# A change to a kernel

A Trainium2 kernel in raw Bass. Each change is traced through the code before it is run; then its result is given, and at the end why.

## The inputs

From the reference program:

~~~python
D_MODEL = 1024
BATCH = 1
SEQ = 256
DEPTH = 1
N_MIXERS = 4
RMS_EPS = 1e-6
N_MOD = 6
SB_HEADS = 16
SB_HEAD_DIM = D_MODEL // SB_HEADS
SB_QBLOCK = 128
GLA_HEADS = 4
GLA_DK = D_MODEL // (2 * GLA_HEADS)
GLA_DV = D_MODEL // GLA_HEADS
GLA_GATE_RANK = 16
GLA_GATE_TAU = 16.0
GLA_CHUNK = 64
GLA_IN = 2 * GLA_HEADS * GLA_DK + 2 * GLA_HEADS * GLA_DV + GLA_GATE_RANK
CONV_WIDTH = 3
DIL_PATTERNS = ((128, 1), (512, 4), (2048, 16))
DIL_GROUPS = len(DIL_PATTERNS)
DIL_HEADS = 8
DIL_HEAD_DIM = 64
DIL_QBLOCK = 128
MOE_GROUPS = 4
MOE_PER_GROUP = 8
MOE_EXPERTS = MOE_GROUPS * MOE_PER_GROUP
MOE_TOPK = 2
MOE_D_FF = D_MODEL // 2
MOE_BLOCK = 128
N_SB = (DEPTH + 3) // N_MIXERS
N_GLA = (DEPTH + 2) // N_MIXERS
N_CONV = (DEPTH + 1) // N_MIXERS
N_DIL = DEPTH // N_MIXERS
DEPTH_2 = 2
HEAD_DIM = 64
Q_BLOCK = 128
NEG_INF = -1e30
A_HEADS = 8
A_LATENT = 256
IDX_HEADS = 8
IDX_DIM = 64
TOPK_MAX = 256
B_HEADS = 4
C_HEADS = 16
REL_BUCKETS = 32
REL_MAX_DIST = 128
PEER_HEADS = 8
def setup_inputs(seed=0):
    out = dict(first_inputs(seed))
    for name, value in second_inputs(seed + 1).items():
        if name != "x":
            out[name + "_2"] = value
    return out
def setup_inputs(seed=0):
    import zlib
    import numpy as np
    out = dict(_drawn_inputs(seed))
    spreads = {}
    factors = {'ada_b': 3.432,
     'norm_g': 3.775,
     'moe_b_grp': 8.0,
     'moe_b_exp': 8.0,
     'norm_mix_2': 5.2,
     'norm_ffn_2': 4.685,
     'norm_final_2': 2.81,
     'a_kv_norm_2': 8.0,
     'b_subln_2': 8.0}
    for name, (base, spread) in spreads.items():
        noise = np.random.default_rng([zlib.crc32(name.encode()), seed]).standard_normal(out[name].shape)
        drawn = base * np.exp(spread * noise) if base else spread * noise
        out[name] = __import__('jax').numpy.asarray(drawn.astype(out[name].dtype))
    for name, factor in factors.items():
        out[name] = (out[name] * factor).astype(out[name].dtype)
    return out
~~~

## The kernel

This version passes the check below. Parts that the changes do not touch are left out, as marked.

~~~python
import math
from contextlib import ExitStack
import concourse.bass as bass
# ... lines 4 to 9 stand in the diff
ACT = mybir.ActivationFunctionType
AX_X = mybir.AxisListType.X
P = 128
D = 1024
KC = D // P
T = 256
NT = T // P
HALF = D // 2
EPS = 1e-6
NEG = -1e30
LOWEST = -3.0e38
TAKEN = -3.3e38
HEAD = 64
MAPS = 16
SCALE = HEAD ** -0.5
MAPW = 3 * P
IDX_HEADS = 8
DSA_TOP = 64
DSA_HEADS = 8
DIFF_HEADS = 4
# ... lines 30 to 36 left out
SLOTS = 64
PEER_HEADS = 8
PEER_K = 16
NKEYS = 128
PEER_EXPERTS = NKEYS * NKEYS
RING = 8
BODY = 32
def rel_bucket_ranges():
    exact = REL_BUCKETS // 2
    bucket = []
    for d in range(T):
        if d < exact:
            bucket.append(d)
        else:
            bucket.append(min(REL_BUCKETS - 1, exact + int(math.log(d / exact) / math.log(128 / exact) * exact)))
    return [(b, bucket.index(b), T - 1 - bucket[::-1].index(b)) for b in sorted(set(bucket))]
def two_block_kernel(nc, I, out):
    with ExitStack() as ctx:
        def sb(name, shape, dt=F32):
            return ctx.enter_context(nc.sbuf_tensor("sb_" + name, shape, dt))
        def sem(name):
            return ctx.enter_context(nc.semaphore(name))
        ps = ctx.enter_context(nc.psum_tensor("psum", [P, 8, HALF], F32))
        rel_rows_d = nc.dram_tensor("rel_rows_d", [REL_HEADS, P, MAPW], F32).ap()
        x = sb("x", [P, NT, D])
        row = sb("row", [P, D])
        ident = sb("ident", [P, P])
        iota = sb("iota", [P, P])
        iota_16 = sb("iota_16", [P, PEER_K], BF16)
        ones = sb("ones", [P, P])
        zeros = sb("zeros", [P, P])
        neg_ones = sb("neg_ones", [P, P])
        neg_tri = sb("neg_tri", [P, P])
        before = sb("before", [P, P])
        causal_add = sb("causal_add", [P, MAPW])
        token_sel = sb("token_sel", [P, BODY], BF16)
        vec_cols = sb("vec_cols", [P, 2, 112])
        mod_cols = sb("mod_cols", [P, 3, 6, KC])
        c_silu = sb("c_silu", [P, 2 * KC])
        a_cols = sb("a_cols", [P, KC])
        ssq = sb("ssq", [P, 2, NT])
        var = sb("var", [P, NT])
        std = sb("std", [P, NT])
        rstd = sb("rstd", [P, NT])
        small = sb("small", [P, 256])
        peer_neg_i = sb("peer_neg_i", [P, T])
        peer_neg_j = sb("peer_neg_j", [P, T])
        peer_g = sb("peer_g", [P, T])
# ... lines 85 to 91 stand in the diff
            assert at + words <= AREA, (at, shape)
            v = area[:, at:at + words]
            if dt != F32:
                v = v.bitcast(dt)
            if len(shape) == 2:
                v = v.rearrange("p (a b) -> p a b", b=shape[1])
# ... lines 98 to 103 stand in the diff
        qkT = view(16384, MAPS, T)
        v_tok = view(20480, NT, D)
        oT = view(22528, KC, T)
        AT = 24576
        vec_raw = view(2048, 2, P)
        THIRD = 2 * D
        PIECES = 9 * KC
        EARLY = 6 * KC
        ADA_AT = 28416
        ada_acc = {"mix1": [view(ADA_AT + THIRD * i, THIRD) for i in range(2)]}
        ada_ring = {"mix1": [view(ADA_AT + THIRD * (2 + i), THIRD) for i in range(6)]}
        def ada_stage(n):
            return ("mix1", n) if n < EARLY else ("even", n - EARLY)
        consts_made = sem("consts_made")
        vec_loaded = sem("vec_loaded")
        x_loaded = sem("x_loaded")
        x_done = sem("x_done")
        row_loaded = sem("row_loaded")
        ada_loaded = [sem(f"ada_loaded{i}") for i in range(6)]
# ... lines 123 to 146 left out
        def named(name):
            if name not in sems:
                sems[name] = sem(name)
            return sems[name]
# ... lines 151 to 167 left out
        def sb_groups():
            w = I["sb_w_in"][0]
            for g in range(4):
                group("mix1", w[:, g * HALF:(g + 1) * HALF], "F", hT, qkT[:, 4 * g:4 * g + 4, :], SCALE if g < 2 else 1.0)
            for g in range(2):
                group("mix1", w[:, (4 + g) * HALF:(5 + g) * HALF], "T", hT, v_tok[:, :, g * HALF:(g + 1) * HALF])
            for g in range(2):
                group("mix1", I["sb_w_out"][0][:, g * HALF:(g + 1) * HALF], "T", oT, g, by="residual")
        def even_groups():
# ... lines 177 to 188 left out
            for g in range(2):
                group("even", I["even_w_out_2"][0][:, g * HALF:(g + 1) * HALF], "T", oT, g, by="residual")
        def odd_groups():
            w = I["odd_w_in_2"][0]
            group("odd", w[:, 3072:3088], "C", hT, None, by="dve")
            for g in range(4):
                group("odd", w[:, g * HALF:(g + 1) * HALF], "F", hT, qkT[:, 4 * g:4 * g + 4, :], SCALE if g < 2 else 1.0)
            for g in range(2):
                group("odd", w[:, (4 + g) * HALF:(5 + g) * HALF], "T", hT, v_tok[:, :, g * HALF:(g + 1) * HALF])
            for g in range(2):
                group("odd", I["odd_w_out_2"][0][:, g * HALF:(g + 1) * HALF], "T", oT, g, by="residual")
        def peer_groups(layer):
            w = I["peer_w_q_2"][layer]
            for g in range(4):
                group(f"peer{layer}", w[:, g * HALF:(g + 1) * HALF], "F", hT, qkT[:, 4 * g:4 * g + 4, :])
# ... lines 204 to 217 left out
        h_tok = view(2048, NT, D)
        moe_at = ((24576, 24576 + 4096, 24576 + 8192), (36864, 36864 + 4096, 16384))
        moe_w = [[view(moe_at[b][i], (KC, KC, FF // P)[i], (FF, FF, D)[i]) for i in range(3)] for b in range(2)]
# ... lines 221 to 256 left out
        y_e = [view(M + 5888 + 512 * b, HALF) for b in range(2)]
# ... lines 258 to 260 left out
        def overflow(eng, one_pass):
            eng.wait_ge(named("passes_known"), 1)
            n = eng.value_load(passes[0:1, 0:1], min_val=1, max_val=T // SLOTS)
            with eng.If(n > 1):
                with eng.Fori(1, n) as p:
# ... lines 266 to 288 left out
        LAM_INIT = 0.8 - 0.6 * math.exp(0.0)
        C_HEADS = MAPS
        f_logit = view(AT + T, T)
        f_abs = view(AT + 2 * T, T)
        f_log = view(AT + 3 * T, T)
        neg_ident = view(AT + 4 * T, C_HEADS)
        forget_col = view(AT + 4 * T + C_HEADS, 1)
        SOFTMAX = {"even": [], "odd": []}
        for m in range(MAPS):
            if m < DSA_HEADS:
                SOFTMAX["even"].append(dict(m=m, kind="head", n=m, turn=m, av=MAPS + m))
            else:
                hb = (m - DSA_HEADS) // 2
                SOFTMAX["even"].append(dict(m=m, kind="second" if m % 2 else "first", n=m, turn=DSA_HEADS + hb, hb=hb))
            SOFTMAX["odd"].append(dict(m=m, kind="head", n=MAPS + m, turn=DSA_HEADS + DIFF_HEADS + m, av=MAPS + DSA_HEADS + m))
        def both_tiles(t, nt):
            return t[:, 0:P] if nt == 0 else t[:, P:MAPW]
        def wait_read(eng, d):
            if d["kind"] == "head":
                eng.wait_ge(av_done, d["av"] + 1)
            else:
                eng.wait_ge(named("diff_av"), d["hb"] + 1)
        C_WORDS = NKEYS * T
# ... lines 312 to 325 stand in the diff
        part_mid = view(UV + D, NT, D, dt=BF16)
        part_lo = view(UV + 2 * D, NT, D, dt=BF16)
        part_rest = view(UV + 3 * D, NT, D)
        K = 20480
        HP = 2 * PEER_HEADS
        GQ = HP // 4
        GH = GQ // 2
        key_top = view(K, NT * HP, PEER_K)
        key_at = view(K + 512, NT * HP, PEER_K, dt=U32)
        key_num = view(K + 1024, NT * HP, PEER_K, dt=BF16)
        key_left = view(K + 1536, GQ, NKEYS)
        cand = view(K + 2560, GH, PEER_K * PEER_K)
        cand_left = view(K + 3584, GH, PEER_K * PEER_K)
        key_score = view(K + 10240, HP, NKEYS)
        best = view(K + 6144, NT * PEER_HEADS, PEER_K)
        best_at = view(K + 6400, NT * PEER_HEADS, PEER_K, dt=U32)
        GK = GH * PEER_K
        best_hi = view(K + 6656, GK, dt=U32)
        best_lo = view(K + 6784, GK, dt=U32)
        best_row = view(K + 6912, GK, dt=BF16)
        best_col = view(K + 7040, GK, dt=BF16)
        match = [view(K + 7168 + GK * PEER_K * i, GK, PEER_K, dt=BF16) for i in range(2)]
        pick_i = view(K + 9216, NT, P)
        pick_j = view(K + 9472, NT, P)
        gate = view(K + 9728, NT * PEER_HEADS, PEER_K)
        gate_sum = view(K + 9984, NT * PEER_HEADS)
        peer_num = small[:, P:2 * P]
        dots = small[:, 0:BODY]
        gelu = small[:, BODY:2 * BODY]
        coef = small[:, 2 * BODY:3 * BODY]
        idx_ring = [small[:, 3 * BODY + 8 * s:3 * BODY + 8 * s + 8].bitcast(U32) for s in range(2)]
# ... lines 357 to 362 stand in the diff
        ADA = [(I["ada_w"][0], 0), (I["ada_w_2"][0], KC), (I["ada_w_2"][1], KC)]
        BIAS_AT = [(0, 64), (1, 0), (1, 48)]
        st_abs = [view(AT + MAPW * i, MAPW) for i in range(2)]
        st_exp = [view(AT + MAPW * (2 + i), MAPW) for i in range(2)]
        st_ln = [view(AT + MAPW * (4 + i), MAPW) for i in range(2)]
        st_keep = [view(AT + MAPW * (6 + i), MAPW) for i in range(2)]
        st_a = [view(AT + MAPW * (8 + i), MAPW) for i in range(2)]
        RB = AREA - REL_HEADS * MAPW - 4 * HEAD - 3
        rel_maps = view(RB, REL_HEADS, MAPW)
        lam_vec = view(RB + REL_HEADS * MAPW, 4, HEAD)
        kv_gain = view(RB + REL_HEADS * MAPW + 4 * HEAD, LATENT // P)
        subln_raw = view(RB + REL_HEADS * MAPW + 4 * HEAD + 2, 1)
        rel_heads, rel_near, rel_far = small[:, 0:REL_BUCKETS], peer_neg_i, peer_neg_j
        def map_q(m):
            lo = HEAD * (m % 2)
            return qkT[lo:lo + HEAD, m // 2, :], qkT[lo:lo + HEAD, MAPS // 2 + m // 2, :]
        def diag_blocks(t):
            return t.rearrange("p (b c) -> p b c", c=P)[:, 0:3:2, :]
        ROW_TURN = {"mix1": 1, "moe": 2, "even": 3, "peer0": 4, "odd": 5, "peer1": 6}
# ... lines 382 to 384 left out
        def _(sp):
            def load_row(stage, vector):
                sp.wait_ge(x_done, x_updates(stage))
                sp.dma_start(row[:, :], vector.rearrange("(a n) -> a n", a=1).broadcast_to([P, D])).then_inc(row_loaded, 16)
# ... lines 389 to 405 left out
            def load_group(n, g, first):
# ... lines 407 to 410 left out
                cols = g["w"].shape[1]
                nk = g["w"].shape[0] // P
# ... lines 413 to 424 left out
            for vector, half, at in VECS:
                rows = vector.shape[0] // P
                sp.dma_start(vec_raw[at:at + rows, half, :], vector.rearrange("(k p) -> k p", p=P)).then_inc(vec_loaded, 16)
# ... lines 428 to 438 left out
            def load_expert(e, b, part):
                for i, w in ((0, I["moe_w_gate"]), (1, I["moe_w_up"]), (2, I["moe_w_down"])):
                    if part == i // 2:
                        src = w[0, bass.ds(e, 1)].rearrange("e (k p) f -> p (e k) f", p=P)
                        sp.dma_start(moe_w[b][i], src).then_inc(named(("gu_loaded", "down_loaded")[part] + str(b)), 16)
            def load_pass(p):
                with sp.Fori(1, PAIRS) as i:
# ... lines 446 to 480 left out
            rows = rel_rows_d.tensor
            sp.dma_start(rel_maps[:, :, P:MAPW], bass.AP(rows, P - 1, [[MAPW - 1, P], [P * MAPW, REL_HEADS], [1, T]])
                         ).then_inc(named("rel_loaded"), 16)
            sp.dma_start(rel_maps[:, :, 0:P], bass.AP(rows, 2 * P - 1, [[MAPW - 1, P], [P * MAPW, REL_HEADS], [1, P]])
                         ).then_inc(named("rel_loaded"), 16)
            load_mixer("even", EARLY, [0, 0, 3, 1, 1, 1, 1, 1, 1, 0, 15])
            def peer(stage):
                L = layer_of(stage)
                sp.wait_ge(x_done, x_updates(stage))
                sp.dma_start(keys_raw[:, :, :], I["peer_sub_keys_2"][L].rearrange("a n d -> n a d")).then_inc(named("keys_loaded"), 16)
                load_stage(stage)
                sp.wait_ge(named("parts_made"), L + 1)
                for q in range(8):
                    lo = 32 * (q % 4)
                    for n, part in enumerate((part_hi, part_mid, part_lo)):
                        sp.dma_start(h_parts[32 * n:32 * n + 32, q, :], part[lo:lo + 32, q // 4, :]).then_inc(named("h_parts_loaded"), 16)
                sp.wait_ge(named("dots_done"), RING + T * (L + 1))
                v = I["peer_v_2"][L].rearrange("(i j) d -> j i d", j=NKEYS)
                def load_v(c, s):
                    sp.dma_start(v_rows[s], v[:, bass.ds(c * VI, VI), :]).then_inc(named(f"v_loaded{s}"), 16)
                for s in range(2):
# ... lines 502 to 508 stand in the diff
            sp.dma_start(forget_col[0:C_HEADS, :], I["odd_b_forget_2"][0].rearrange("(h a) -> h a", a=1)).then_inc(named("forget_loaded"), 16)
            load_stage("odd")
            peer("peer1")
            load_row("all", I["norm_final_2"])
            sp.wait_ge(named("rel_stored"), 32)
            sp.wait_ge(x_done, x_updates("all") + 1)
            sp.dma_start(out[0].rearrange("(t p) d -> p t d", p=P), x[:, :, :]).then_inc(stored, 16)
            sp.wait_ge(stored, 16)
        @block.gpsimd
        def _(pool):
            step = stepper(pool, pool_step)
            step(pool.memset(ident[:, :], 0.0))
            step(pool.affine_select(out=ident[:, :], in_=ident[:, :], compare_op=ALU.not_equal, fill=1.0,
                                    base=0, pattern=[[-1, P]], channel_multiplier=1))
            pool.sem_inc(ident_made, 1)
            step(pool.memset(ones[:, :], 1.0))
            step(pool.memset(neg_ones[:, :], -1.0))
            step(pool.memset(zeros[:, :], 0.0))
            step(pool.memset(causal_add[:, :], 0.0))
# ... lines 528 to 541 left out
            pool.sem_inc(consts_made, 1)
# ... lines 543 to 547 left out
            pool.sem_inc(named("rel_made"), 1)
# ... lines 549 to 556 left out
            def peer(stage):
# ... lines 558 to 561 left out
                pool.sem_inc(named("h_parts_cleared"), 1)
                pool.wait_ge(named("h_parts_loaded"), 24 * 16 * (L + 1))
                for t in range(NT):
                    pool.wait_ge(named("experts_made"), NT * L + t + 1)
                    with pool.Fori(t * BODIES // NT, (t + 1) * BODIES // NT) as g:
                        for b in range(BODY // RING):
                            at = g * BODY + b * RING
                            pool.tensor_copy(idx_ring[b % 2], peer_e[:, bass.ds(at, RING)]).then_inc(named("idx_copied"), 1)
                            pool.wait_ge(named("idx_copied"), g * (BODY // RING) + (L * T // RING + b + 1))
                            for s in range(RING):
                                pool.wait_ge(named("dots_done"), at + (L * T + s + 1))
                                pool.sem_inc(named("gathers_begun"), 1)
                                pool.indirect_dma_start(u_rows[s], None, u, bass.IndirectOffsetOnAxis(ap=idx_ring[b % 2][:, s:s + 1], axis=0)
# ... lines 575 to 578 left out
        def _(act):
            step = stepper(act, act_step)
            def roots(stage):
                n = x_updates(stage)
                for i in range(2):
# ... lines 584 to 587 left out
                    if X_PARTS[stage] == "halves":
                        cols = slice(i * HALF, (i + 1) * HALF)
# ... lines 590 to 596 left out
            def norm(stage):
# ... lines 598 to 600 left out
                act.activation(xn[:, 1, :], x[:, 1, :], ACT.Copy, scale=rstd[:, 1:2]).then_inc(xn_done[1], 1)
                act.wait_ge(named("a_cols_made"), n + 1)
                for half in range(2):
                    act.wait_ge(xt_done, 4 * n + half + 3)
                    for j in range(4):
                        k = 4 * half + j
                        last = act.activation(hT[:, k, P:T], ps[:, 2 + half, j * P:(j + 1) * P], ACT.Identity,
                                              bias=mod_cols[:, a, v, k:k + 1], scale=a_cols[:, k:k + 1])
                    last.then_inc(hT_done, 1)
            def take(n, g):
# ... lines 611 to 614 left out
                cols = g["w"].shape[1]
                if g["kind"] == "F":
                    src = ps[:, b:b + 2, :].rearrange("p b (f t) -> p (b f) t", t=T)
                    act.activation(g["dst"], src, ACT.Copy, scale=g["scale"]).then_inc(proj_out, 1)
                elif g["kind"] == "T":
                    act.activation(g["dst"], ps[:, b:b + 2, 0:cols], ACT.Copy, scale=g["scale"]).then_inc(proj_out, 1)
                else:
                    step(act.activation(kidx[:, :], ps[:, b, 0:T], ACT.Copy))
                    act.activation(widx[:, :, :], ps[:, b + 1, 0:16].rearrange("p (t h) -> p t h", t=NT), ACT.Copy,
                                   scale=IDX_HEADS ** -0.5).then_inc(proj_out, 1)
            def take_av(h, n):
                act.wait_ge(av_done, n + 1)
                lo = HEAD * (h % 2)
                act.activation(oT[lo:lo + HEAD, h // 2, :], ps[lo:lo + HEAD, 6, 0:T],
                               ACT.Copy).then_inc(av_out, 1)
            def take_row(stage, bank):
                act.wait_ge(named("row_made"), ROW_TURN[stage])
                act.activation(row[:, :], ps[:, bank:bank + 2, :].rearrange("p b n -> p (b n)"), ACT.Copy).then_inc(row_loaded, 16)
            act.wait_ge(named("vec_turned"), 1)
            act.activation(c_silu[:, :], ps[:, 5, 0:2 * KC], ACT.Silu).then_inc(c_ready, 1)
            act.activation(vec_cols[:, 0, :], ps[:, 5, 0:112], ACT.Copy)
            act.activation(vec_cols[:, 1, 0:96], ps[:, 5, P:P + 96], ACT.Copy).then_inc(named("vec_ready"), 1)
# ... lines 637 to 659 left out
            def moe_pass(p):
                def take_xe(j, buf):
                    act.wait_ge(named("xe_psum"), p * SENT + j + 1)
                    act.activation(xe[buf].rearrange("p k s -> p (k s)"), ps[:, 4:6, :].rearrange("p b n -> p (b n)"),
                                   ACT.Copy).then_inc(named("xe_ready"), 1)
                take_xe(0, 0)
                with act.Fori(0, PAIRS // 2) as i:
                    for h in range(2):
# ... lines 668 to 672 left out
                        for b in range(2):
                            act.wait_ge(named("y_done"), p * EXPERTS + 4 * i + (2 * h + b + 1))
                            act.activation(y_e[b], ps[:, 6 + b, :], ACT.Copy).then_inc(named("y_ready"), 1)
            norm("moe")
            take_row("moe", 6)
            for b in range(4):
                act.wait_ge(named("ht_psum"), b + 1)
                act.activation(h_tok[:, b // 2, (b % 2) * HALF:(b % 2 + 1) * HALF], ps[:, b, :],
                               ACT.Copy).then_inc(named("h_tok_ready"), 1)
            act.sem_inc(named("y_ready"), 2)
# ... lines 683 to 693 left out
            def softmax_attention(stage):
# ... lines 695 to 707 left out
                def take_turned(d, before_last):
# ... lines 709 to 711 left out
                    act.activation(sm_pT[d["turn"] % 2], ps[:, d["turn"] % 2, 0:MAPW], ACT.Copy).then_inc(named("turned_out"), 1)
# ... lines 713 to 754 left out
            def peer(stage):
# ... lines 756 to 758 left out
                for b in range(4):
                    act.wait_ge(named("ht_psum"), 4 * (L + 1) + b + 1)
                    act.activation(h_tok[:, b // 2, (b % 2) * HALF:(b % 2 + 1) * HALF], ps[:, b, :],
                                   ACT.Copy).then_inc(named("h_tok_ready"), 1)
                act.wait_ge(named("keys_psum"), L + 1)
                act.activation(keysT.rearrange("p a n -> p (a n)"), ps[:, 4, 0:2 * P], ACT.Copy).then_inc(named("keysT_ready"), 1)
                def copy_keys(i):
                    act.wait_ge(named("key_scored"), 4 * L + i + 1)
                    act.activation(key_score[:, GQ * i:GQ * (i + 1), :].rearrange("p q n -> p (q n)"), ps[:, 6 + i % 2, :],
                                   ACT.Copy).then_inc(named("keys_copied"), 1)
# ... lines 769 to 778 left out
                def take_coef(g, m):
                    act.wait_ge(named("spread_done"), g * SUB + (2 + L * T // 4 + m + 1))
                    act.sem_inc(named("coef_begun"), 1)
                    act.activation(coef_all[:, bass.ds(g * BODY + 4 * m, 4), :], ps[:, 4 + m % 2, :].rearrange("p (t i) -> p t i", i=P),
                                   ACT.Copy).then_inc(named("coef_out"), 1)
                def key_hots(g, m):
                    n = g * SUB + (L * T // 4 + m + 1)
                    act.wait_ge(named("spread_done"), n)
                    act.sem_inc(named("hots_begun"), 1)
                    for j in range(8):
                        key = (peer_neg_i, peer_neg_j)[j // 4]
                        last = act.activation(hots[m % 2][:, j, :], iota[:, :], ACT.Abs,
                                              bias=key[:, bass.ds(g * BODY + 4 * m + j % 4, 1)])
                    last.then_inc(named("hots_apart"), 1)
                    act.wait_ge(named("hots_apart"), n)
                    act.activation(hots[m % 2], hots[m % 2], ACT.Relu, scale=-1.0, bias=1.0).then_inc(named("hots_made"), 1)
                def coefs_of_body(g, first=False):
                    for b in range(BODY // RING):
                        for m in (2 * b - 3, 2 * b - 2):
                            if m >= 0 or not first:
                                take_coef(g, m)
                        act.wait_ge(named("dots_done"), g * BODY + (RING + L * T + (b + 1) * RING))
                        cols = slice(b * RING, (b + 1) * RING)
                        act.activation(gelu[:, cols], dots[:, cols], ACT.Gelu_apprx_tanh).then_inc(named("gelu_done"), 1)
                        for m in range(2 * b, 2 * b + 2):
                            key_hots(g, m)
                coefs_of_body(0, first=True)
                coefs_of_body(1)
                exp_gates(1)
                with act.Fori(2, BODIES) as g:
# ... lines 809 to 826 stand in the diff
            take_row("odd", 4)
            act.wait_ge(named("f_made"), 1)
            step(act.activation(f_abs[0:C_HEADS, :], f_logit[0:C_HEADS, :], ACT.Abs))
            step(act.activation(f_log[0:C_HEADS, :], f_abs[0:C_HEADS, :], ACT.Exp, scale=-1.0))
            act.activation(f_log[0:C_HEADS, :], f_log[0:C_HEADS, :], ACT.Ln, bias=1.0).then_inc(named("f_log_done"), 1)
            for n, g in groups_of("odd"):
                take(n, g)
            softmax_attention("odd")
            peer("peer1")
            roots("all")
        @block.tensor
        def _(pe):
            def project(n, g):
                pe.wait_ge(w_loaded[n % 3], w_turns(n))
                if n >= 2:
                    pe.wait_ge(proj_out, n - 1)
                w = wring[n % 3]
                nk = g["w"].shape[0] // P
                cols = g["w"].shape[1]
# ... lines 846 to 869 left out
            def transpose_norm(stage):
                n = NORM[stage][0]
                for b in range(4):
                    t, half = b // 2, b % 2
                    pe.wait_ge(xn_done[t], n + 1)
                    for k in range(4):
                        last = pe.transpose(ps[:, b, k * P:(k + 1) * P], xn[:, t, (4 * half + k) * P:(4 * half + k + 1) * P],
# ... lines 877 to 879 left out
            def values(h, n, pT):
# ... lines 881 to 884 left out
                pe.matmul(o, v_tok[:, 0, h * HEAD:(h + 1) * HEAD], pT[:, 0:T], start=True, stop=False, skip_group_check=True)
                pe.matmul(ps[lo:lo + HEAD, 6, P:T], v_tok[:, 1, h * HEAD:(h + 1) * HEAD], pT[:, T:MAPW],
                          start=False, stop=True, skip_group_check=True).then_inc(av_done, 1)
# ... lines 888 to 917 left out
            def stick_scores(h):
# ... lines 919 to 922 left out
                pe.matmul(z[:, 0:T], k[:, 0:P], q, start=True, stop=False, skip_group_check=True)
                pe.matmul(z[:, T:MAPW], k[:, P:T], q[:, P:T], start=False, stop=True,
                          skip_group_check=True).then_inc(score_done, 1)
            def stick_sums(h):
# ... lines 927 to 929 left out
                pe.matmul(z[:, 0:T], neg_tri[:, :], keep[:, 0:T], start=False, stop=False, skip_group_check=True)
                pe.matmul(z[:, P:T], neg_ones[:, :], keep[:, T:MAPW], start=False, stop=False, skip_group_check=True)
                pe.matmul(z[:, T:MAPW], neg_tri[:, :], keep[:, T:MAPW], start=False, stop=True,
                          skip_group_check=True).then_inc(named("stick_sum"), 1)
# ... lines 934 to 949 left out
            def moe_pass(p):
# ... lines 951 to 960 left out
                def gate_up(i, h, b):
# ... lines 962 to 964 left out
                    for m in range(2):
                        for k in range(KC):
                            for half in range(2):
                                last = pe.matmul(ps[SLOTS * half:SLOTS * (half + 1), 6 + b, m * FF // 2:(m + 1) * FF // 2],
                                                 xe[h][:, k, SLOTS * b:SLOTS * (b + 1)],
                                                 moe_w[b][m][:, k, half * FF // 2:(half + 1) * FF // 2],
                                                 start=(k == 0), stop=(k == KC - 1), skip_group_check=True)
# ... lines 972 to 982 left out
                def down(i, h, b):
                    pe.wait_ge(named(f"down_loaded{b}"), p * (PAIRS * 16) + 32 * i + 16 * (h + 1))
                    pe.wait_ge(named("operands_out"), with_pass + 4 * i + (2 * h + b + 2))
                    for f in range(FF // P):
                        for half in range(2):
                            last = pe.matmul(ps[SLOTS * half:SLOTS * (half + 1), 6 + b, :],
                                             turned[b][:, f % 2, SLOTS * (f // 2):SLOTS * (f // 2 + 1)],
                                             moe_w[b][2][:, f, half * HALF:(half + 1) * HALF],
                                             start=(f == 0), stop=(f == FF // P - 1), skip_group_check=True)
                    last.then_inc(named("y_done"), 1)
                def combine(b, ready):
                    pe.wait_ge(named("y_ready"), ready)
                    for t in range(NT):
                        for half in range(2):
                            rows = slice(SLOTS * half, SLOTS * (half + 1))
                            last = pe.matmul(ps[:, 2 * t + half, :], turned[b][rows, 2 + t, :], y_e[b][rows, :],
                                             start=False, stop=True, skip_group_check=True)
                    last.then_inc(named("comb_done"), 1)
                dispatch(0, first=True)
                with pe.Fori(0, PAIRS // 2) as i:
# ... lines 1003 to 1030 left out
            for b in range(4):
                pe.matmul(ps[:, b, :], zeros[:, :], x[:, 0, 0:HALF], start=True, stop=False, skip_group_check=True)
# ... lines 1033 to 1042 left out
            pe.matmul(ps[:, 0, :], zeros[:, :], x[:, 0, 0:HALF], start=False, stop=True,
                      skip_group_check=True).then_inc(named("moe_combined"), 1)
            def softmax_attention(stage):
                maps = SOFTMAX[stage]
                def scores(i):
# ... lines 1048 to 1053 left out
                    pe.matmul(z[:, 0:P], q[:, 0:P], k[:, 0:P], start=True, stop=False, skip_group_check=True)
                    last = pe.matmul(z[:, P:MAPW], q[:, P:T], k[:, 0:T], start=False, stop=not forget, skip_group_check=True)
                    if forget:
                        pick = neg_ident[0:C_HEADS, d["m"]:d["m"] + 1].broadcast_to([C_HEADS, P])
                        pe.matmul(z[:, 0:P], pick, f_cum[0:C_HEADS, 0:P], start=False, stop=False, skip_group_check=True)
                        last = pe.matmul(z[:, P:MAPW], pick, f_cum[0:C_HEADS, :], start=False, stop=True, skip_group_check=True)
# ... lines 1060 to 1068 left out
                def weigh(d):
# ... lines 1070 to 1076 left out
                    pe.matmul(o, v[:, 0, :], pT[:, 0:T], start=True, stop=False, skip_group_check=True)
                    pe.matmul(o[:, P:T], v[:, 1, :], pT[:, T:MAPW], start=False, stop=True,
                              skip_group_check=True).then_inc(named("diff_av"), 1)
# ... lines 1080 to 1101 left out
            def idx_scores(h):
# ... lines 1103 to 1107 left out
                pe.matmul(z[:, 0:P], q[:, 0:P], k[:, 0:P], start=True, stop=False, skip_group_check=True)
                pe.matmul(z[:, P:MAPW], q[:, P:T], k[:, 0:T], start=False, stop=True, skip_group_check=True).then_inc(score_done, 1)
# ... lines 1110 to 1124 left out
            for half in range(2):
                last = pe.matmul(ps[:, 4 + half, :], ones[:, :], diff_sq[:, 2 * half:2 * half + 2, :].rearrange("p h t -> p (h t)"),
# ... lines 1127 to 1132 left out
            def peer(stage):
# ... lines 1134 to 1181 left out
                def rows_of_body(g, first=False):
                    for i in range(BODY):
                        b, s = i // RING, i % RING
                        pe.wait_ge(named("dots_done"), g * BODY + (L * T + i + RING - 1))
                        for half in range(2):
                            last = pe.matmul(ps[:, 2 * (i % 2) + half, :], token_sel[:, i:i + 1].broadcast_to([P, P]),
                                             h_parts[:, bass.ds(g, 1), half * HALF:(half + 1) * HALF].rearrange("p g n -> p (g n)"),
                                             start=True, stop=True)
                        last.then_inc(named("row_spread"), 1)
                        m = {1: 2 * b - 3, 5: 2 * b - 2}.get(s)
                        if m is not None and (m >= 0 or not first):
                            spread(g, m)
                rows_of_body(0, first=True)
                with pe.Fori(1, 3) as g:
                    rows_of_body(g)
                turn_picks(1)
                with pe.Fori(3, BODIES) as g:
                    rows_of_body(g)
                for m in range(SUB - 3, SUB):
                    spread(BODIES - 1, m)
                pe.wait_ge(named("dots_done"), RING + T * (L + 1))
                for b in range(4):
# ... lines 1204 to 1217 stand in the diff
            transpose_norm("odd")
            make_row("odd", 4)
            odd = groups_of("odd")
            for n, g in odd[:-2]:
                project(n, g)
            pe.wait_ge(proj_out, odd[-3][0] + 1)
            pe.wait_ge(named("f_summed"), 1)
            softmax_attention("odd")
            pe.wait_ge(av_out, MAPS + DSA_HEADS + MAPS)
            for n, g in odd[-2:]:
                project(n, g)
            peer("peer1")
        @block.vector
        def _(dve):
            step = stepper(dve, dve_step)
            def rms(stage):
                n = x_updates(stage)
                dve.wait_ge(ssq_done, n + 1)
                if X_PARTS[stage] == "halves":
                    step(dve.tensor_tensor(ssq[:, 0, :], ssq[:, 0, :], ssq[:, 1, :], ALU.add))
                dve.tensor_scalar(var[:, :], ssq[:, 0, :], 1.0 / D, EPS, ALU.mult, ALU.add).then_inc(var_done, 1)
# ... lines 1239 to 1241 left out
            def norm(stage):
# ... lines 1243 to 1248 left out
                for half in range(2):
                    dve.wait_ge(xt_done, 4 * n + half + 1)
                    for j in range(4):
                        k = 4 * half + j
                        last = dve.tensor_scalar(hT[:, k, 0:P], ps[:, half, j * P:(j + 1) * P], a_cols[:, k:k + 1],
                                                 mod_cols[:, a, v, k:k + 1], ALU.mult, ALU.add)
                    last.then_inc(hT_done, 1)
            def residual(stage):
                r = x_updates(stage)
                dve.wait_ge(row_loaded, 16 * (r + 1))
                for half, (n, g) in enumerate(groups_of(stage)[-2:]):
                    dve.wait_ge(proj_done, n + 1)
                    b = 2 * (n % 2)
                    cols = slice(half * HALF, (half + 1) * HALF)
                    dve.tensor_tensor(xn[:, :, cols], ps[:, b:b + 2, :], row[:, cols].unsqueeze(1).broadcast_to([P, NT, HALF]),
# ... lines 1264 to 1266 left out
                    dve.wait_ge(x_parts, 2 * r + half + 1)
                dve.sem_inc(x_done, 1)
# ... lines 1269 to 1287 left out
            def take_third(n):
                dve.wait_ge(ada_sums, n + 1)
                half, at = BIAS_AT[n // 3]
                at += 16 * (n % 3)
                dve.tensor_tensor(mod_cols[:, n // 3, 2 * (n % 3):2 * (n % 3) + 2, :].rearrange("p v k -> p (v k)"),
                                  ps[:, 7, 0:16], vec_cols[:, half, at:at + 16], ALU.add).then_inc(mod_made, 1)
# ... lines 1294 to 1316 left out
            def moe_pass(p):
                def places(j):
                    for b in range(2):
                        for t in range(NT):
                            last = dve.tensor_scalar(disp[:, t, SLOTS * b:SLOTS * (b + 1)], iota[:, 0:SLOTS],
                                                     rank[:, t, bass.ds(2 * j + b, 1)], None, ALU.is_equal)
                    last.then_inc(named("disp_made"), 1)
                def weighted_places(e, b):
                    for t in range(NT):
                        last = dve.tensor_scalar(comb[b][:, t, :].rearrange("p (a s) -> p a s", a=2),
                                                 iota[:, 0:SLOTS].unsqueeze(1).broadcast_to([P, 2, SLOTS]),
                                                 rank[:, t, bass.ds(e, 1)], weight[:, t, bass.ds(e, 1)], ALU.is_equal, ALU.mult)
# ... lines 1329 to 1332 left out
                with dve.Fori(0, PAIRS // 2) as i:
# ... lines 1334 to 1351 left out
            def moe_route():
# ... lines 1353 to 1408 left out
                dve.sem_inc(named("rank_made"), 1)
            def residual_banks(stage, done):
# ... lines 1411 to 1416 left out
                dve.sem_inc(x_done, 1)
            def norm_rows(stage):
# ... lines 1419 to 1424 left out
                dve.sem_inc(x_done, 1)
            norm("moe")
            moe_route()
            dve.sem_inc(named("operands_out"), 1)
# ... lines 1429 to 1484 left out
            step(dve.tensor_tensor(neg_lam, lam_exp[:, 1:2], lam_exp[:, 0:1], ALU.subtract))
# ... lines 1486 to 1524 left out
            def peer(stage):
# ... lines 1526 to 1529 left out
                step(dve.tensor_tensor(part_rest[:, :, :], h_tok[:, :, :], part_hi[:, :, :], ALU.subtract))
                step(dve.tensor_copy(part_mid[:, :, :], part_rest[:, :, :]))
                dve.tensor_tensor(part_lo[:, :, :], part_rest[:, :, :], part_mid[:, :, :], ALU.subtract).then_inc(named("parts_made"), 1)
                def best_of_group(t, i):
# ... lines 1534 to 1537 left out
                    rows = [(t * HP + GQ * i + j, key_score[:, GQ * i + j, :] if t else ps[:, 4 + i % 2, j * P:(j + 1) * P],
                             key_left[:, j, :]) for j in range(GQ)]
                    for r, s, _ in rows:
                        last = dve.max(key_top[:, r, 0:8], s)
                    step(last)
                    for r, s, left in rows:
# ... lines 1544 to 1546 left out
                    if t == 0:
                        dve.sem_inc(named("keys_read"), 1)
                    for r, _, left in rows:
                        last = dve.max(key_top[:, r, 8:16], left)
                    step(last)
                    for r, _, left in rows:
# ... lines 1553 to 1594 left out
                def gates_begin(t):
                    heads = slice(t * PEER_HEADS, (t + 1) * PEER_HEADS)
                    dve.tensor_tensor(gate[:, heads, :], best[:, heads, :], best[:, heads, 0:1].broadcast_to(full), ALU.subtract
# ... lines 1598 to 1605 left out
                def take_picks(t):
# ... lines 1607 to 1611 left out
                    step(dve.scalar_tensor_tensor(peer_num[:, :], peer_neg_i[:, cols], -float(NKEYS), peer_neg_j[:, cols], ALU.mult, ALU.subtract))
# ... lines 1613 to 1618 left out
                def coefs(g, b):
                    n = g * (BODY // RING) + (L * T // RING + b + 1)
                    at = b % (BODY // RING) * RING
                    dve.wait_ge(named("gelu_done"), n)
                    dve.tensor_tensor(coef[:, at:at + RING], gelu[:, at:at + RING], peer_g[:, bass.ds(g * BODY + b * RING, RING)], ALU.mult
                                      ).then_inc(named("coef_made"), 1)
                    dve.wait_ge(named("coef_made"), n)
                def weigh_hots(g, m):
                    n = g * SUB + (L * T // 4 + m + 1)
                    dve.wait_ge(named("hots_made"), n)
                    dve.sem_inc(named("weigh_begun"), 1)
                    dve.tensor_tensor(hot_i[m % 2], hot_i[m % 2], coef[:, 4 * (m % SUB):4 * (m % SUB) + 4].unsqueeze(2).broadcast_to([P, 4, P]),
                                      ALU.mult).then_inc(named("hots_weighed"), 1)
                def dots_of_body(g, between, first=False):
                    for i in range(BODY):
                        b, s = i // RING, i % RING
                        dve.wait_ge(named(f"u_loaded{s}"), g * (16 * BODY // RING) + (L * T // RING + b + 1) * 16)
                        dve.wait_ge(named("row_spread"), g * BODY + (L * T + i + 1))
                        dve.tensor_tensor_reduce(u_rows[s], u_rows[s], ps[:, 2 * (i % 2):2 * (i % 2) + 2, :].rearrange(
                            "p b n -> p (b n)"), 1.0, 0.0, ALU.mult, ALU.add, dots[:, i:i + 1]).then_inc(named("dots_done"), 1)
                        if b >= 1 or not first:
                            if s == 3:
                                coefs(g, b - 1)
                                weigh_hots(g, 2 * (b - 1))
                            if s == 7:
                                weigh_hots(g, 2 * (b - 1) + 1)
                        if s == 7 and b in between:
                            between[b]()
                dots_of_body(0, {1: lambda: best_of_group(1, 0), 3: lambda: best_of_group(1, 1)}, first=True)
                dots_of_body(1, {1: lambda: best_of_group(1, 2), 3: lambda: best_of_group(1, 3)})
                gates_begin(1)
                dots_of_body(2, {1: lambda: gates_end(1)})
                take_picks(1)
                with dve.Fori(3, BODIES) as g:
                    dots_of_body(g, {})
# ... lines 1654 to 1659 stand in the diff
            peer("peer0")
            norm("odd")
            n = groups_of("odd")[0][0]
            dve.wait_ge(proj_done, n + 1)
            dve.wait_ge(named("forget_loaded"), 16)
            step(dve.tensor_scalar(f_logit[0:C_HEADS, :], ps[0:C_HEADS, 2 * (n % 2), 0:T], forget_col[0:C_HEADS, 0:1], None, ALU.add))
            dve.sem_inc(proj_out, 1)
            dve.sem_inc(named("f_made"), 1)
            dve.wait_ge(named("f_log_done"), 1)
            step(dve.scalar_tensor_tensor(f_log[0:C_HEADS, :], f_logit[0:C_HEADS, :], 0.0, f_log[0:C_HEADS, :], ALU.min, ALU.subtract))
            step(dve.tensor_tensor_scan(f_cum[0:C_HEADS, :], ones[0:C_HEADS, 0:1].broadcast_to([C_HEADS, T]), f_log[0:C_HEADS, :],
                                        0.0, ALU.mult, ALU.add))
            dve.tensor_scalar(neg_ident[0:C_HEADS, :], ident[0:C_HEADS, 0:C_HEADS], -1.0, None, ALU.mult).then_inc(named("f_summed"), 1)
            softmax_attention("odd", lambda m: causal_add[:, :])
            residual("odd")
            peer("peer1")
            norm_rows("all")
INPUTS = [
    "x", "c", "ada_w", "ada_b", "norm_g", "final_g", "sb_w_in", "sb_w_out", "moe_w_grp", "moe_b_grp", "moe_w_exp",
# ... lines 1679 to 1682 left out
def kernel(**inputs):
# ... lines 1684 to 1688 left out
    for name in INPUTS:
        a = np.ascontiguousarray(inputs[name])
        arrays["in_" + name] = a
        args[name] = nc.dram_tensor("in_" + name, a.shape, mybir.dt.from_np(a.dtype), kind="ExternalInput").ap()
    out = nc.dram_tensor("out_x", (1, T, D), F32, kind="ExternalOutput").ap()
# ... lines 1694 to 1696 left out
~~~

## The check

Each version is built for the chip and then run in the instruction-level simulator with its race detector on. The run must end, and the outputs must be finite and agree with the reference within bounds. A version can fail by a data race, a semaphore race, a deadlock, NaN or inf, wrong values, a read of memory that it has not written, or a refusal by the build. The simulator fills memory that was never written with NaN and refuses most reads of bytes that still belong to an earlier tile. The race detector takes semaphore waits and drains, with what follows from them, as order. Queue order serves between TensorE's matmuls and transposes, except in the row-tile case below; on another engine it does not order a compute instruction's write after an earlier compute instruction's read, whatever the distance. It also counts as data races, when nothing orders them, two engines on one PSUM bank and 32-partition quadrant, reads included; two matmuls from different row tiles of one tiling mode into one bank and quadrant; and two Pool instructions in which different Q7 cores both read or both write the same 16 partitions, the cores being counted from each operand's start partition. A wait on an engine's compute instruction covers its earlier compute instructions. Most reads of SBUF or PSUM bytes last written under another tensor's name are refused, padding included.

## Change 1, to the kernel above

~~~diff
--- before.py
+++ after.py
@@ -4,6 +4,7 @@
 from concourse import mybir
 F32 = mybir.dt.float32
 BF16 = mybir.dt.bfloat16
+F32R = mybir.dt.float32r
 U32 = mybir.dt.uint32
 I32 = mybir.dt.int32
 ALU = mybir.AluOpType
@@ -85,7 +86,11 @@
         peer_e = sb("peer_e", [P, T], U32)
         passes = sb("passes", [P, 1], I32)
         AREA = 47104
-        area = sb("area", [P, AREA])
+        with nc.sbuf_tensor("sb_area", [P, AREA], F32) as area:
+            pass
+        F32R_AT = AREA - 5 * D * 2
+        area_start = sb("area_start", [P, F32R_AT])
+        f32r_area = sb("f32r_area", [P, AREA - F32R_AT], F32R)
         def view(at, *shape, dt=F32):
             n = math.prod(shape)
             words = n if dt != BF16 else n // 2
@@ -98,6 +103,14 @@
             if len(shape) == 3:
                 v = v.rearrange("p (a b c) -> p a b c", b=shape[1], c=shape[2])
             return v
+        def start_view(at, *shape):
+            n = math.prod(shape)
+            assert at + n <= F32R_AT, (at, shape)
+            return area_start[:, at:at + n].rearrange("p (a b) -> p a b", b=shape[1])
+        def f32r_view(at, *shape):
+            n = math.prod(shape)
+            assert at >= F32R_AT and at + n <= AREA, (at, shape)
+            return f32r_area[:, at - F32R_AT:at - F32R_AT + n].rearrange("p (a b) -> p a b", b=shape[1])
         hT = view(0, KC, T)
         xn = view(2048, NT, D)
         wring = [view(4096 + 4096 * i, KC, HALF) for i in range(3)]
@@ -312,14 +325,17 @@
         coef_all = view(0, T, NKEYS)
         UV = C_WORDS
         u_rows = [view(UV + D * s, D) for s in range(RING)]
-        VI = 4
-        v_rows = [view(UV + VI * D * s, VI, D) for s in range(2)]
+        VI = 2
+        v_rows = [start_view(UV + VI * D * s, VI, D) for s in range(2)]
+        v_high = [f32r_view(UV + VI * D * (2 + s), VI, D) for s in range(2)]
+        v_low = [f32r_view(UV + VI * D * (4 + s), VI, D) for s in range(2)]
         h_parts = view(UV + RING * D, 8, D, dt=BF16)
         AB = UV + RING * D + 4 * D
         hots = [view(AB + 8 * P * s, 8, P) for s in range(2)]
         hot_i = [h[:, 0:4, :] for h in hots]
         hot_j = [h[:, 4:8, :] for h in hots]
-        coef_ring = [view(AB + VI * T * s, VI, T) for s in range(2)]
+        coef_high = [f32r_view(AB + VI * T * s, VI, T) for s in range(2)]
+        coef_low = [f32r_view(AB + VI * T * (2 + s), VI, T) for s in range(2)]
         keys_raw = view(AB, 2, P)
         keysT = view(AB + 2 * P, 2, P)
         part_hi = view(UV, NT, D, dt=BF16)
@@ -357,6 +373,7 @@
         BODIES = T // BODY
         SUB = BODY // 4
         CHUNKS = NKEYS // VI
+        by_key = start_view(0, T, NKEYS).rearrange("p t i -> p i t")
         def layer_of(stage):
             return int(stage[-1])
         block = ctx.enter_context(nc.Block())
@@ -502,7 +519,7 @@
                     load_v(s, s)
                 with sp.Fori(1, CHUNKS // 2) as m:
                     for s in range(2):
-                        sp.wait_ge(named("v_used"), 2 * m + (L * CHUNKS + s - 1))
+                        sp.wait_ge(named("v_split"), 2 * m + (L * CHUNKS + s - 1))
                         load_v(2 * m + s, s)
             peer("peer0")
             sp.wait_ge(x_done, x_updates("odd"))
@@ -809,18 +826,20 @@
                     coefs_of_body(g)
                 for m in range(SUB - 3, SUB):
                     take_coef(BODIES - 1, m)
-                by_key = coef_all.rearrange("p t i -> p i t")
                 act.wait_ge(named("coef_out"), 2 + T // 4 * (L + 1))
-                def take_keys(c, s):
-                    act.activation(coef_ring[s], by_key[:, bass.ds(c * VI, VI), :], ACT.Copy).then_inc(named("keys_out"), 1)
                 act.wait_ge(named("spread_done"), 2 + T // 4 * (L + 1))
+                act.wait_ge(named("dots_done"), RING + T * (L + 1))
+                def take_high(m, s):
+                    act.activation(coef_high[s], by_key[:, bass.ds((2 * m + s) * VI, VI), :], ACT.Copy).then_inc(named("coef_high_made"), 1)
+                    act.wait_ge(named(f"v_loaded{s}"), m * 16 + (L * CHUNKS // 2 + 1) * 16)
+                    act.activation(v_high[s], v_rows[s], ACT.Copy).then_inc(named("v_high_made"), 1)
                 for s in range(2):
-                    take_keys(s, s)
+                    take_high(0, s)
                 with act.Fori(1, CHUNKS // 2) as m:
                     for s in range(2):
                         act.wait_ge(named("v_used"), 2 * m + (L * CHUNKS + s - 1))
-                        act.sem_inc(named("keys_begun"), 1)
-                        take_keys(2 * m + s, s)
+                        act.sem_inc(named("high_begun"), 1)
+                        take_high(m, s)
             act.sem_inc(named("coef_out"), 2)
             peer("peer0")
             norm("odd")
@@ -1204,14 +1223,14 @@
                     pe.matmul(ps[:, b, :], zeros[:, :], x[:, 0, 0:HALF], start=True, stop=False, skip_group_check=True)
                 with pe.Fori(0, CHUNKS // 2) as m:
                     for s in range(2):
-                        pe.wait_ge(named(f"v_loaded{s}"), m * 16 + (L * CHUNKS // 2 + 1) * 16)
-                        pe.wait_ge(named("keys_out"), 2 * m + (L * CHUNKS + s + 1))
+                        pe.wait_ge(named("v_split"), 2 * m + (L * CHUNKS + s + 1))
                         for i in range(VI):
                             for t in range(NT):
-                                for half in range(2):
-                                    last = pe.matmul(ps[:, 2 * t + half, :], coef_ring[s][:, i, t * P:(t + 1) * P],
-                                                     v_rows[s][:, i, half * HALF:(half + 1) * HALF], start=False, stop=True,
-                                                     skip_group_check=True)
+                                for weights, rows in ((coef_high, v_high), (coef_high, v_low), (coef_low, v_high)):
+                                    for half in range(2):
+                                        last = pe.matmul(ps[:, 2 * t + half, :], weights[s][:, i, t * P:(t + 1) * P],
+                                                         rows[s][:, i, half * HALF:(half + 1) * HALF], start=False, stop=True,
+                                                         skip_group_check=True)
                         last.then_inc(named("v_used"), 1)
             pe.sem_inc(named("spread_done"), 2)
             peer("peer0")
@@ -1654,6 +1673,12 @@
                 coefs(BODIES - 1, BODY // RING - 1)
                 weigh_hots(BODIES - 1, SUB - 2)
                 weigh_hots(BODIES - 1, SUB - 1)
+                with dve.Fori(0, CHUNKS // 2) as m:
+                    for s in range(2):
+                        dve.wait_ge(named("coef_high_made"), 2 * m + (L * CHUNKS + s + 1))
+                        dve.tensor_tensor(coef_low[s], by_key[:, bass.ds((2 * m + s) * VI, VI), :], coef_high[s], ALU.subtract)
+                        dve.wait_ge(named("v_high_made"), 2 * m + (L * CHUNKS + s + 1))
+                        dve.tensor_tensor(v_low[s], v_rows[s], v_high[s], ALU.subtract).then_inc(named("v_split"), 1)
                 dve.wait_ge(named("v_used"), CHUNKS * (L + 1))
                 residual_banks(stage, None)
             dve.sem_inc(named("dots_done"), RING)
~~~

### Trace

1. Hunks in order.
- `F32R` dtype name is added.
- `area` is allocated in a `with ... pass` and closed; `area_start` (F32) and `f32r_area` (F32R) are allocated next.
- `start_view` and `f32r_view` are added.
- `VI` goes from 4 to 2; `v_rows` moves to `start_view`; `v_high`, `v_low`, `coef_high`, `coef_low` are f32r views; `coef_ring` goes.
- `by_key` becomes `start_view(0, T, NKEYS)`, rearranged.
- SP waits on `v_split` instead of `v_used`.
- ACT: `take_keys` becomes `take_high`, with `dots_done` and `v_loaded` waits.
- PE: one wait on `v_split`, three products per key in place of one.
- DVE: a new loop writes `coef_low` and `v_low`.

2. Layout. `F32R_AT` = 47104 - 5*1024*2 = 36864, so `area_start` has 36864 words and `f32r_area` 10240. The sum is 47104 words, equal to the closed `area`. The column space does not grow, and the two new tensors are evidently meant to lie on the same bytes as the closed one. `view` still slices `area`: `v = area[:, at:at + words]`. Three names therefore cover one range: `sb_area`, `sb_area_start`, `sb_f32r_area`.

3. Do the new views fit? `UV` = `C_WORDS` = 128*256 = 32768. With `VI*D` = 2048, `v_rows` covers 32768 to 36864, ending exactly at `F32R_AT`. `v_high` covers 36864 to 40960, `v_low` 40960 to 45056. `AB` = 32768 + 8192 + 4096 = 45056; `VI*T` = 512, so `coef_high` covers 45056 to 46080 and `coef_low` 46080 to 47104. `by_key` ends at 32768. Both asserts hold at every slot.

4. Are the old contents of these bytes finished with? `v_rows` and `v_high` overlay `u_rows`, which DVE uses until its last dot. SP waits for `dots_done` at `RING + T * (L + 1)` before the first load, and ACT now waits for the same before `take_high`. `v_low` overlays `h_parts`, read by PE row matmuls; DVE waited for `row_spread` for each row before its dot. `coef_high` and `coef_low` overlay `hots`; ACT waits for the final `spread_done`, and DVE's first write follows `coef_high_made`, hence that wait. These overlays are ordered.

5. Slot reuse, with `CHUNKS` = 64, L = 0. First trip: ACT makes chunks 0 and 1 after `v_loaded{s}` at 16. DVE waits for `coef_high_made` 1, writes `coef_low[0]`, waits for `v_high_made` 1, writes `v_low[0]`, and raises `v_split` to 1. PE waits for `v_split` 1, then raises `v_used`. At m = 1, s = 0 ACT waits for `v_used` 1 before overwriting slot 0, and SP waits for `v_split` 1 before reloading `v_rows[0]`. At m = 17, s = 1, chunk 35, both wait for 34, so chunk 33 is complete. Last trip: m = 31, s = 1, chunk 63, wait for 62; PE waits for 64 and DVE finally for `v_used` 64. For L = 1 each target gains 64, and the load target starts at 32*16 + 16. The counts agree.

6. Does the `v_split` wait protect ACT's read of `v_rows`? ACT's copy raises `v_high_made`, DVE waits for it before its subtraction, and `v_split` follows. Both readers are covered. `coef_low` has no increment of its own, but it precedes the `v_split` instruction on DVE, and a wait on that instruction covers earlier ones. No deadlock appears: SP's first two loads need no `v_split`, and nothing in chunk 0 needs a later chunk.

7. Operands. Both matmul operands are F32R in all three products; the outputs are 512 columns in banks 0 to 3, one bank each, which the Trainium skill's PSUM page gives as the limit. The opening zero matmul sets the bank, and the rest add with `start=False`. hi*hi + hi*lo + lo*hi leaves out only lo*lo, so the numerical loss is small. DVE and ACT operands lie in SBUF at 128 partitions. This raises no finding.

8. Who writes the bytes of each new name before its first read? `v_rows`: SP's DMA writes `v_rows[s]`, under `sb_area_start`, the name ACT and DVE read. `v_high`, `coef_high`: ACT writes under `sb_f32r_area`; `v_low`, `coef_low`: DVE, the same name. These match.

9. Who writes `by_key`? Its first reader is `act.activation(coef_high[s], by_key[:, bass.ds((2 * m + s) * VI, VI), :], ACT.Copy)`, at words 0 to 32768 of `sb_area_start`. The producer is `take_coef`: `act.activation(coef_all[:, bass.ds(g * BODY + 4 * m, 4), :], ...)`, and the unchanged line is `coef_all = view(0, T, NKEYS)`, a slice of `area`. Those bytes are last written under `sb_area`. The removed line `by_key = coef_all.rearrange("p t i -> p i t")` kept writer and reader under one name; the new one does not. Is there a write under `sb_area_start` in between? The only printed writer through `start_view` is the `v_rows` DMA at 32768 and above. No line closes this.

10. The effect. The check refuses most reads of bytes last written under another tensor's name. In `peer("peer0")` the first `take_high(0, 0)` reads tokens 0 to 255 for keys 0 and 1, all written as `coef_all`. Equal addresses do not help, since ownership goes by name. This happens on every schedule. DVE's `coef_low` subtraction repeats the same read later.

11. Could something else fail earlier? `area` is used after its context closed, by every `view`; earlier stages write and read those bytes under the one name `sb_area`, so each read finds its own writer. A builder objection to a closed tensor is possible, but no printed line shows one. The orderings of steps 4 to 6 leave no race ahead of it.

12. Forecast: the counts, overlays and arithmetic should hold, and the run should reach the value phase of the first PEER layer. There the first read of `by_key`, under `sb_area_start`, should be refused because the bytes still belong to `sb_area`. A refusal by the build over the closed tensor ranks second.

Verdict before the run: it reads memory that it has not written, or goes out of bounds (chance of passing: 17 in 100).

### Result

The version read memory that it had not written, or went out of bounds.

~~~text
RuntimeError: Attempt to read data for sbuf tensor sb_area_start (id: 33) accessed memory that's potentially conflicting with
  - sb_area (line 89, 
~~~

## Trying a fix

Steps 9 and 10 found this: `sb_area_start` (id 33) is the `by_key` view, and `sb_area`, line 89, is the name under which `coef_all` was written; the message is cut after that. The writer has to take the reader's name, so `coef_all` moves.

~~~diff
--- before.py
+++ after.py
@@ -323,5 +323,5 @@
                 eng.wait_ge(named("diff_av"), d["hb"] + 1)
         C_WORDS = NKEYS * T
-        coef_all = view(0, T, NKEYS)
+        coef_all = start_view(0, T, NKEYS)
         UV = C_WORDS
         u_rows = [view(UV + D * s, D) for s in range(RING)]
~~~

`take_coef` now writes words 0 to 32768 under `sb_area_start`, the name both readers of `by_key` use; shape and addresses stay, and 32768 is below 36864. Key tables in the same range stay under `sb_area`: safe if ownership goes by the bytes written, since their reads precede the overwriting tokens. Left-out users of `coef_all`, or a fault in the split products or in the second layer's reuse of `h_parts`, remain the risk. A pass is more likely than not. Chance of passing: 70 in 100.

The patched version passed the check.

The run confirms that the name was the fault; the patched version was not run on a chip. The patch moves no address, value or wait, so the program does the same and only the check is quiet; it gives up nothing of the change. "The writer has to take the reader's name" is too strong: by the code the reader could take the writer's instead, through `by_key = coef_all.rearrange("p t i -> p i t")`, which no run tested.

## Why change 1 failed

The rule is the check's own: most reads of SBUF or PSUM bytes last written under another tensor's name are refused, as this read was. Before the change the removed line derived `by_key` from `coef_all`, so writer and reader shared one name. A chip has no tensor names and would read the coefficients just written, ordered by the wait on `coef_out`; only the checker objects (not run on a chip).

The trace in hindsight. The cause was reached. Step 9 decided it by finding no write under the new name to the words that `by_key` reads, and step 10 applied the naming rule; both hold. Recounted: 47104 - 10240 = 36864, `v_rows` 32768 to 36864, `v_high` to 40960, `v_low` to 45056, `coef_low` to 47104, and the waits 34 and 62 hold. The doubt in steps 11 and 12, a builder objection to the closed `area`, is settled: the build went through, and the patched version keeps that closed tensor. Its pass also bears out steps 4 to 7 in the simulator, since the patch leaves those lines alone.

To carry over. When a change lays a second tensor name over bytes that an older name still covers, check for each view of those bytes, moved or not, that the last write to the bytes before each of its reads goes through the same name, not merely the same offset.
